# A change to a kernel

A Trainium2 kernel in Tile. Each change is traced through the code before it is run; then its result is given, and at the end why.

## The inputs

From the reference program:

~~~python
D_MODEL = 2048
BATCH = 1
SEQ = 256
DEPTH = 2
HEAD_DIM = 128
ROT_DIM = HEAD_DIM // 4
ROPE_THETA = 500000.0
NORM_EPS = 1e-6
D_FF = 4 * D_MODEL
D_PLE = 256
N_A_LAYERS = DEPTH // 2
N_B_LAYERS = DEPTH - N_A_LAYERS
QBLOCK = 128
NEG_INF = -1e30
FORCE_SCORE = 1e9
TINY = 1e-20
DILATED_GROUPS = ((128, 1), (512, 4), (2048, 16))
HEADS_PER_GROUP_A = D_MODEL // (2 * HEAD_DIM)
NSA_HEADS = D_MODEL // HEAD_DIM
NSA_KV_GROUPS = 4
CMP_LEN = 32
CMP_STRIDE = 16
CMP_HIDDEN = 2 * HEAD_DIM
SLC_LEN = 64
SLC_TOP_N = 16
WIN_LEN = 512
N_NSA_BRANCH = 3
kernel_name = "yoco_dilated_nsa_hybrid"
_drawn_inputs = setup_inputs
def setup_inputs(seed: int = 0) -> dict:
    key = jax.random.key(seed)
    ks = jax.random.split(key, 24)
    f32 = jnp.float32
    def nrm(k, shape, fan_in, scale=1.0):
        return jax.random.normal(k, shape, f32) * (scale * fan_in ** -0.5)
    def gain(k, shape):
        return 1.0 + 0.02 * jax.random.normal(k, shape, f32)
    GA = len(DILATED_GROUPS)
    a_in_cols = 3 * GA * HEADS_PER_GROUP_A * HEAD_DIM
    a_out_rows = HEADS_PER_GROUP_A * HEAD_DIM
    b_q_cols = NSA_HEADS * HEAD_DIM + N_NSA_BRANCH * NSA_HEADS
    kv_cols = 6 * NSA_KV_GROUPS * HEAD_DIM
    return {
        "x": jax.random.normal(ks[0], (BATCH, SEQ, D_MODEL), f32),
        "p": jax.random.normal(ks[1], (DEPTH, BATCH, SEQ, D_PLE), f32),
        "a_w_in": nrm(ks[2], (N_A_LAYERS, D_MODEL, a_in_cols), D_MODEL),
        "a_w_out": nrm(ks[3], (N_A_LAYERS, a_out_rows, D_MODEL), a_out_rows),
        "b_w_qg": nrm(ks[4], (N_B_LAYERS, D_MODEL, b_q_cols), D_MODEL),
        "b_w_out": nrm(ks[5], (N_B_LAYERS, NSA_HEADS * HEAD_DIM, D_MODEL), NSA_HEADS * HEAD_DIM),
        "kv_norm_g": gain(ks[6], (D_MODEL,)),
        "w_kv_shared": nrm(ks[7], (D_MODEL, kv_cols), D_MODEL),
        "cmp_pe_k": 0.1 * jax.random.normal(ks[8], (CMP_LEN, HEAD_DIM), f32),
        "cmp_w1_k": nrm(ks[9], (CMP_LEN * HEAD_DIM, CMP_HIDDEN), CMP_LEN * HEAD_DIM),
        "cmp_w2_k": nrm(ks[10], (CMP_HIDDEN, HEAD_DIM), CMP_HIDDEN, 2.0),
        "cmp_pe_v": 0.1 * jax.random.normal(ks[11], (CMP_LEN, HEAD_DIM), f32),
        "cmp_w1_v": nrm(ks[12], (CMP_LEN * HEAD_DIM, CMP_HIDDEN), CMP_LEN * HEAD_DIM),
        "cmp_w2_v": nrm(ks[13], (CMP_HIDDEN, HEAD_DIM), CMP_HIDDEN, 2.0),
        "attn_norm_g": gain(ks[14], (DEPTH, D_MODEL)),
        "mlp_norm_g": gain(ks[15], (DEPTH, D_MODEL)),
        "mlp_w1": nrm(ks[16], (DEPTH, D_MODEL, D_FF), D_MODEL),
        "mlp_w2": nrm(ks[17], (DEPTH, D_FF, D_MODEL), D_FF, 0.5),
        "ple_norm_g": gain(ks[18], (DEPTH, D_MODEL)),
        "ple_w_gate": nrm(ks[19], (DEPTH, D_MODEL, D_MODEL), D_MODEL),
        "ple_w_proj": nrm(ks[20], (DEPTH, D_PLE, D_MODEL), D_PLE, 0.5),
        "final_norm_g": gain(ks[21], (D_MODEL,)),
    }
def setup_inputs(seed=0):
    import zlib
    import numpy as np
    out = dict(_drawn_inputs(seed))
    spreads = {}
    factors = {'kv_norm_g': 6.148,
     'cmp_pe_k': 4.098,
     'attn_norm_g': 6.448,
     'mlp_norm_g': 3.634,
     'ple_norm_g': 64.0,
     'final_norm_g': 7.596,
     'cmp_pe_v': 8.0}
    for name, (base, spread) in spreads.items():
        noise = np.random.default_rng([zlib.crc32(name.encode()), seed]).standard_normal(out[name].shape)
        drawn = base * np.exp(spread * noise) if base else spread * noise
        out[name] = __import__('jax').numpy.asarray(drawn.astype(out[name].dtype))
    for name, factor in factors.items():
        out[name] = (out[name] * factor).astype(out[name].dtype)
    return out
~~~

## The kernel

This version passes the check below. Parts that the changes do not touch are left out, as marked.

~~~python
import math
from contextlib import ExitStack
import numpy as np
import concourse.bass as bass
import concourse.tile as tile
from concourse import mybir
from concourse._compat import with_exitstack
F32 = mybir.dt.float32
F32R = mybir.dt.float32r
AF = mybir.ActivationFunctionType
ALU = mybir.AluOpType
P = 128
D = 2048
T = 256
KT = D // P
DH = 128
EPS = 1e-6
SCALE = DH ** -0.5
NEG = -1e30
TINY = 1e-20
HA = 8
NGA = 3
HB = 16
GB = 4
NFB = 4
CH = 1024
ROPE_SWAP = [(j + 16) % 32 for j in range(32)]
DMA_AHEAD = 7
SPLIT_AHEAD = 3
RAW_BUFS, HI_BUFS, LO_BUFS = 4, 6, 5
G_ATTN, G_MLP, G_PLE, G_KV, G_FIN = 0, 2, 4, 6, 7
def f32(ap):
    return ap.bitcast(F32)
class Program:
    def __init__(self):
        self.steps, self.active, self.waiting, self.after = [], [], [], []
    def op(self, fn):
        self.steps.append((None, fn))
    def chunk(self, src, fn):
        self.steps.append((src, fn))
    def collect(self, fn):
        kept, self.steps = self.steps, []
        fn()
        got, self.steps = self.steps, kept
        return got
    def advance(self):
        started, self.waiting = self.waiting, []
        going = []
        for g in self.active + started:
            try:
                (self.after if next(g) == "tensor" else going).append(g)
            except StopIteration:
                pass
        self.active = going
    def finish_tensor(self):
        after, self.after = self.after, []
        for g in after:
            self.begin(g)
    def until(self, cond):
        for _ in range(100):
            if cond():
                return
            self.advance()
            self.finish_tensor()
        raise RuntimeError("a step waits for what no earlier step makes")
    def begin(self, g):
        try:
            next(g)
            self.active.append(g)
        except StopIteration:
            pass
    def run(self, load, copy, sub):
        srcs = [s for s, _ in self.steps if s is not None]
        raw, hi, lo = {}, {}, {}
        loaded = at = copied = subbed = 0
        for src, fn in self.steps:
            if src is None:
                g = fn()
                if g is not None:
                    self.begin(g)
                continue
            starting = at < KT // 2
            if starting:
                self.advance()
            ahead = max(0, min(SPLIT_AHEAD, at - KT // 2 + 2))
            while loaded < len(srcs) and loaded <= at + DMA_AHEAD:
                if loaded >= RAW_BUFS and loaded - RAW_BUFS >= subbed:
                    break
                raw[loaded] = load(loaded, srcs[loaded])
                loaded += 1
            while copied < loaded and copied <= at + ahead + (ahead > 0):
                hi[copied] = copy(raw[copied])
                copied += 1
            while subbed < copied and subbed <= at + ahead:
                lo[subbed] = sub(raw.pop(subbed), hi[subbed])
                subbed += 1
            if not starting:
                self.advance()
            self.waiting += fn(hi.pop(at), lo.pop(at)) or []
            self.finish_tensor()
            at += 1
        self.until(lambda: not self.active and not self.waiting)
@with_exitstack
def kernel_body(ctx: ExitStack, tc: tile.TileContext, a: dict, out: bass.AP):
    nc = tc.nc
    ctx.enter_context(tc.manual_schedule())
    prog = Program()
    const = ctx.enter_context(tc.tile_pool(name="const", bufs=1))
    xpool = ctx.enter_context(tc.tile_pool(name="x", bufs=1))
    stat = ctx.enter_context(tc.tile_pool(name="stat", bufs=2))
    tmp = ctx.enter_context(tc.tile_pool(name="tmp", bufs=2))
    xap = ctx.enter_context(tc.tile_pool(name="xa", bufs=KT))
    wpool = ctx.enter_context(tc.tile_pool(name="w", bufs=4))
    pspool = ctx.enter_context(tc.tile_pool(name="ps", bufs=1, space=bass.MemoryType.PSUM))
    cur = {}
    def open_pool(key):
        es = ExitStack()
        cur[key] = es.enter_context(tc.tile_pool(name=key, reuse_waits="tile", bufs=1))
        cur[key + "/es"] = es
    def close_pool(key):
        cur.pop(key)
        cur.pop(key + "/es").close()
    def bank():
        return pspool.tile([P, 512], F32, tag="mm", name="mm", bufs=4)
    def banks2():
        return pspool.tile([P, 2, 512], F32, tag="at", name="at", bufs=2)
    gains = const.tile([P, 8, KT], F32, name="gains")
    nc.sync.dma_start(gains, a["gains"])
    xp = [xpool.tile([P, 2 * T], F32, name=f"x{j}") for j in range(KT // 2)]
    x = [xp[k // 2][:, k % 2 * T:(k % 2 + 1) * T] for k in range(KT)]
    ones = const.tile([P, P], F32, name="ones")
    nc.vector.memset(ones, 1.0)
    ident = const.tile([P, P], F32, name="ident")
    ropeC = const.tile([32, T], F32, name="ropeC")
    ropeS = const.tile([32, T], F32, name="ropeS")
    pair = const.tile([P, 64], F32, name="pair")
    warm = const.tile([P, 1], F32, name="warm")
    nc.scalar.copy(warm, ones[:, :1])
    def load_x(j):
        nc.sync.dma_start(xp[j], a["xT"][:, j * 2 * T:(j + 1) * 2 * T])
    def load(n, src):
        t = wpool.tile([P, CH], F32, tag="raw", name="raw", bufs=RAW_BUFS)
        nc.sync.dma_start(t, src)
        if n < KT // 2 - 1:
            load_x(n + 1)
        return t
    def copy(t):
        hi = wpool.tile([P, CH], F32R, tag="hi", name="whi", bufs=HI_BUFS)
        nc.scalar.copy(hi, t)
        return hi
    def sub(t, hi):
        lo = wpool.tile([P, CH], F32R, tag="lo", name="wlo", bufs=LO_BUFS)
        nc.vector.tensor_sub(lo, t, f32(hi))
        return lo
    class Norm:
        def __init__(self):
            self.acc, self.n, self.done, self.r = None, 0, 0, None
        def square(self, k, eng=None):
            s = stat.tile([P, T], F32, tag="acc", name="acc") if self.n == 0 else \
                tmp.tile([P, T], F32, tag="sq", name="sq", bufs=3)
            if self.n == 0:
                self.acc = s
            if eng is None:
                nc.scalar.activation(s, x[k], AF.Square)
            else:
                eng.tensor_mul(s, x[k], x[k])
            self.n += 1
            return s
        def add(self, s, eng=None):
            if s is not self.acc:
                (eng or nc.vector).tensor_add(self.acc, self.acc, s)
            self.done += 1
        def column(self, parts):
            ps = banks2()[:, 0, :] if parity[0] else bank()
            for j in range(2):
                for i, p in enumerate(parts):
                    nc.tensor.matmul(ps[:, j:j + 1], p[:, j * P:(j + 1) * P], ones[:, :1],
                                     start=i == 0, stop=i == len(parts) - 1)
            return ps
        def root(self, ps):
            self.v, self.z = (stat.tile([P, 2], F32, tag=n, name=n) for n in ("sv", "sz"))
            nc.vector.tensor_scalar(self.v, ps[:, :2], 1.0 / D, EPS, op0=ALU.mult, op1=ALU.add)
            nc.scalar.activation(self.z, self.v, AF.Sqrt)
        def invert(self):
            v, z = self.v, self.z
            y, r = (stat.tile([P, 2], F32, tag=n, name=n) for n in ("sy", "col"))
            nc.vector.reciprocal(y, z)
            nc.vector.tensor_mul(z, y, y)
            nc.vector.scalar_tensor_tensor(z, z, -0.5, v, op0=ALU.mult, op1=ALU.mult)
            nc.vector.scalar_tensor_tensor(r, z, 1.5, y, op0=ALU.add, op1=ALU.mult)
            self.diag = stat.tile([P, T], F32, tag="diag", name="diag", bufs=1)
            for j in range(2):
                nc.vector.tensor_scalar_mul(self.diag[:, j * P:(j + 1) * P], ident, r[:, j:j + 1])
            self.col = r
        def spread(self, ps):
            nc.tensor.matmul(ps[:, 128:128 + T], ones, self.diag, start=True, stop=True)
            return ps[:, 128:128 + T]
        def factor(self, roped=False):
            while self.done < KT:
                yield
            yield "tensor"
            ps = self.column([self.acc])
            yield
            self.root(ps)
            yield
            self.invert()
            yield "tensor"
            rp = self.spread(ps)
            yield
            r = stat.tile([P, T], F32, tag="sr", name="sr", bufs=1)
            nc.scalar.copy(r, rp)
            if roped:
                yield
                self.rc = stat.tile([P, T], F32, tag="rc", name="rc", bufs=1)
                self.rs = stat.tile([32, T], F32, tag="rs", name="rs", bufs=1)
                nc.vector.tensor_mul(self.rs, r[:32, :], ropeS)
                nc.vector.tensor_copy(self.rc, r)
                nc.vector.tensor_mul(self.rc[:32, :], r[:32, :], ropeC)
            self.r = r
        @property
        def rb(self):
            return self.r
    def split_hi(k, gi):
        t = xap.tile([P, 2 * T], F32R, tag="xa", name="xa")
        nc.scalar.activation(t[:, :T], x[k], AF.Identity, scale=gains[:, gi, k:k + 1])
        return t
    def split_lo(t, k, gi):
        nc.vector.scalar_tensor_tensor(t[:, T:], x[k], gains[:, gi, k:k + 1], f32(t[:, :T]),
                                       op0=ALU.mult, op1=ALU.subtract)
    def split_x(k, gi, to):
        t = split_hi(k, gi)
        yield
        split_lo(t, k, gi)
        to[k] = t
    def renorm(k, gi, to, norm):
        t = split_hi(k, gi)
        s = norm.square(k)
        yield
        split_lo(t, k, gi)
        to[k] = t
        norm.add(s)
    def have(acts, k):
        prog.until(lambda: acts[k] is not None)
        return acts[k]
    def mm_tile(ps, hi, lo, col, rhs, first, last):
        nc.tensor.matmul(ps, hi[:, col:col + P], rhs, start=first, stop=False)
        nc.tensor.matmul(ps[:, :T], lo[:, col:col + P], rhs[:, :T], start=False, stop=last)
    def sum_halves(ps):
        s = tmp.tile([P, T], F32, tag="es", name="es", bufs=4)
        nc.scalar.copy(s, ps[:, :T])
        t = tmp.tile([P, T], F32, tag="et", name="et", bufs=7)
        nc.vector.tensor_add(t, ps[:, T:], s)
        return t
    parity = [0]
    def four_banks():
        parity[0] ^= 1
        if parity[0]:
            return [bank() for _ in range(4)]
        return [p[:, i, :] for p in (banks2(), banks2()) for i in range(2)]
    def delayed(g, n):
        for _ in range(n):
            yield
        yield from g
    def quad(src, nk, acts, done, hooks=None, single_ring=False, late=False):
        st = []
        for c in range(nk // 2):
            def step(hi, lo, c=c):
                if c == 0:
                    st.extend([bank() for _ in range(4)] if single_ring else four_banks())
                for i in range(2):
                    have(acts, 2 * c + i)
                for f in range(4):
                    for i in range(2):
                        k = 2 * c + i
                        mm_tile(st[f], hi, lo, i * 512 + f * P, acts[k], k == 0, k == nk - 1)
                if c < nk // 2 - 1:
                    return []
                return [delayed(done(f, st[f]), f // 2 if late else 0) for f in range(4)]
            prog.chunk(src(c), step)
            for fn in (hooks or {}).get(c, ()):
                prog.op(fn)
    def single(src, acts, done, mid=(), ring=bank, one_half=False):
        st = []
        for c in range(2):
            def step(hi, lo, c=c):
                if c == 0:
                    st.append(ring())
                for i in range(8):
                    k = 8 * c + i
                    if one_half:
                        xg, ps = have(acts, k), st[0][:, :T]
                        wh, wl = hi[:, i * P:(i + 1) * P], lo[:, i * P:(i + 1) * P]
                        nc.tensor.matmul(ps, wh, xg[:, :T], start=k == 0, stop=False)
                        nc.tensor.matmul(ps, wh, xg[:, T:], start=False, stop=False)
                        nc.tensor.matmul(ps, wl, xg[:, :T], start=False, stop=k == KT - 1)
                        continue
                    mm_tile(st[0], hi, lo, i * P, have(acts, k), k == 0, k == KT - 1)
                return [done(st[0])] if c else []
            prog.chunk(src(c), step)
            if c == 0:
                for fn in mid:
                    prog.op(fn)
    def token_major(src, acts, done, hooks=None, ring=bank):
        st = []
        for c in range(KT // 2):
            def step(hi, lo, c=c):
                if c == 0:
                    if ring is bank:
                        st.extend([bank(), bank()])
                    else:
                        b = banks2()
                        st.extend([b[:, 0, :], b[:, 1, :]])
                for i in range(2):
                    k = 2 * c + i
                    xg = have(acts, k)
                    wh, wl = hi[:, i * 512:(i + 1) * 512], lo[:, i * 512:(i + 1) * 512]
                    for j in range(2):
                        xh, xl = xg[:, j * P:(j + 1) * P], xg[:, T + j * P:T + (j + 1) * P]
                        nc.tensor.matmul(st[j], xh, wh, start=k == 0, stop=False)
                        nc.tensor.matmul(st[j], xl, wh, start=False, stop=False)
                        nc.tensor.matmul(st[j], xh, wl, start=False, stop=k == KT - 1)
                return [done(j, st[j]) for j in range(2)] if c == KT // 2 - 1 else []
            prog.chunk(src(c), step)
            for fn in (hooks or {}).get(c, ()):
                prog.op(fn)
    def to_head(ps, norm, dst, roped, mark, late=0):
        t = sum_halves(ps)
        for _ in range(1 + late):
            yield
        while norm.r is None:
            yield
        if callable(dst):
# ... lines 333 to 335 left out
        else:
            sh = tmp.tile([32, T], F32, tag="rsh", name="rsh", bufs=2)
# ... lines 338 to 341 left out
        mark()
    def split_to(dst, src):
        nc.scalar.copy(dst[:, :T], src)
        yield
        nc.vector.tensor_sub(dst[:, T:], src, f32(dst[:, :T]))
    def add_to_x(k, ps):
        nc.vector.tensor_add(x[k], ps[:, :T], x[k])
        nc.vector.tensor_add(x[k], ps[:, T:], x[k])
    def new_x():
        return [None] * KT
    def out_proj(src, nk, oT, gi, to, norm, hooks, single_ring):
        for q in range(4):
            def done(f, ps, q=q):
                add_to_x(4 * q + f, ps)
                yield
                yield from renorm(4 * q + f, gi, to, norm)
            quad(lambda c, q=q: src[q * (nk // 2) + c], nk, oT, done, hooks if q == 0 else None,
                 single_ring and q == 0, True)
            if q == 0 and single_ring:
                prog.op(lambda: parity.__setitem__(0, 1))
    def mlp(layer, xg, norm, to, norm2):
        for b in range(NFB):
            h = [None] * 16
            for q in range(4):
                def done(f, ps, q=q, h=h):
                    t = sum_halves(ps)
                    yield
                    while norm.r is None:
                        yield
                    nc.vector.scalar_tensor_tensor(t, t, 0.0, norm.rb, op0=ALU.max, op1=ALU.mult)
                    yield
                    nc.scalar.activation(t, t, AF.Square)
                    ht = cur["h"].tile([P, 2 * T], F32R, tag="h", name="h", bufs=20)
                    yield from split_to(ht, t)
                    h[4 * q + f] = ht
                base = layer * 128 + (b * 4 + q) * 8
                quad(lambda c, base=base: a["w1"][base + c], KT, xg, done,
                     {4: [norm.factor]} if b == 0 and q == 0 else None, late=True)
            for q in range(4):
                def done(f, ps, q=q, b=b):
                    k = 4 * q + f
                    add_to_x(k, ps)
                    if b == NFB - 1:
                        yield
                        yield from renorm(k, G_PLE + layer, to, norm2)
                base = layer * 128 + (b * 4 + q) * 8
                quad(lambda c, base=base: a["w2"][base + c], 16, h, done, late=True)
    def load_p(layer, to):
        for k in range(2):
            s = cur["h"].tile([P, T], F32, tag="ps", name="ps", bufs=2)
            nc.gpsimd.dma_start(s, a["pT"][layer][:, k * T:(k + 1) * T])
            t = cur["h"].tile([P, 2 * T], F32R, tag="pg", name="pg", bufs=2)
            yield
            yield from split_to(t, s)
            to[k] = t
    def ple(layer, pg, xg, norm, nxt, norm2, last):
        pj = [None] * KT
        def last_gate(ps):
            k = KT - 1
            prog.until(lambda: norm2.done == k)
            t = tmp.tile([P, T], F32, tag="et", name="et", bufs=7)
            nc.vector.tensor_mul(t, ps[:, :T], norm.rb)
            nc.scalar.activation(t, t, AF.Sigmoid)
            nc.scalar.activation(warm, ones[:, :1], AF.Sqrt)
            nc.vector.tensor_mul(t, t, pj[k])
            nc.vector.tensor_add(x[k], x[k], t)
            s = norm2.square(k, nc.vector)
            col = norm2.column([norm2.acc, s])
            norm2.root(col)
            nc.scalar.activation(x[k], x[k], AF.Identity, scale=gains[:, G_FIN, k:k + 1])
            norm2.invert()
            r = norm2.spread(col)
            for j in range(KT // 2):
                x2 = xp[j].rearrange("p (n t) -> p n t", t=T)
                nc.vector.tensor_mul(x2, x2, r[:, None, :].to_broadcast([P, 2, T]))
                (nc.sync, nc.scalar)[j % 2].dma_start(out[:, 2 * j * T:(2 * j + 2) * T], xp[j])
            return
            yield
        def gate_done(k, ps):
            t = sum_halves(ps)
            for _ in range(k % 4 // 2):
                yield
            while norm.r is None:
                yield
            nc.vector.tensor_mul(t, t, norm.rb)
            yield
            nc.scalar.activation(t, t, AF.Sigmoid)
            yield
            nc.vector.tensor_mul(t, t, pj[k])
            nc.vector.tensor_add(x[k], x[k], t)
            yield
            if last or k < 12:
                s = norm2.square(k)
                if last:
                    nc.scalar.activation(x[k], x[k], AF.Identity, scale=gains[:, G_FIN, k:k + 1])
                yield
                norm2.add(s)
            else:
                yield from renorm(k, G_KV, nxt, norm2)
        for q in range(4):
            def proj_done(f, ps, q=q):
                s = tmp.tile([P, T], F32, tag="es", name="es", bufs=4)
                nc.scalar.copy(s, ps[:, :T])
                t = cur["h"].tile([P, T], F32, tag="pj", name="pj", bufs=8)
                nc.vector.tensor_add(t, ps[:, T:], s)
                pj[4 * q + f] = t
                return
                yield
            quad(lambda c, q=q: a["w_proj"][layer * 4 + q], 2, pg, proj_done)
            hooks = {4: [norm.factor]} if q == 0 else {}
            if q == 3 and not last:
                for c in range(6):
                    hooks[c] = [lambda k=k: split_x(k, G_KV, nxt) for k in (2 * c, 2 * c + 1)]
            if q == 3 and last:
                for f in range(4):
                    single(lambda c, f=f: a["w_gl"][2 * f + c], xg,
                           (lambda ps, k=12 + f: gate_done(k, ps)) if f < 3 else last_gate,
                           ring=lambda: banks2()[:, 0, :], one_half=f == 3)
            else:
                quad(lambda c, q=q: a["w_gate"][layer * 32 + q * 8 + c], KT, xg,
                     lambda f, ps, q=q: gate_done(4 * q + f, ps), hooks)
    n_a0, n_m0, n_p0, n_b1, n_m1, n_p1, n_fin = (Norm() for _ in range(7))
    x_a0, x_m0, x_p0, x_kv, x_a1, x_m1, x_p1 = (new_x() for _ in range(7))
    def start0():
        load_x(0)
        open_pool("A")
        pa = cur["A"]
        cur["mA0"] = pa.tile([P, NGA * P], F32, name="mA0")
        cur["mA1"] = pa.tile([P, NGA * T], F32, name="mA1")
    def tables():
        nc.gpsimd.dma_start(ident, a["ident"])
        nc.vector.tensor_add(pair, ident[:, :64], ident[:, 64:])
        nc.gpsimd.dma_start(ropeC, a["ropeC"])
        nc.gpsimd.dma_start(ropeS, a["ropeS"])
        nc.gpsimd.dma_start(cur["mA0"], a["mA0"])
        nc.gpsimd.dma_start(cur["mA1"], a["mA1"])
    prog.op(start0)
    def start_x(k):
        yield from split_x(k, G_ATTN, x_a0)
        s = n_a0.square(k, nc.gpsimd)
        n_a0.add(s, nc.gpsimd)
    prog.op(lambda: start_x(0))
    prog.op(lambda: start_x(1))
    qk, va, ready = {}, {}, {}
    oT = [None] * HA
    def qk_done(h, i, ps):
        if i == 0:
            qk[h] = cur["A"].tile([P, 6 * T], F32, tag="qk", name="qk", bufs=2)
            ready[h] = 0
        def mark():
            ready[h] += 1
        yield from to_head(ps, n_a0, qk[h][:, i * T:(i + 1) * T], True, mark)
    def v_done(u, j, ps):
        if j == 0:
            va[u] = cur["A"].tile([P, 2, 512], F32, tag="va", name="va", bufs=3)
        while n_a0.r is None:
            yield
        nc.scalar.activation(va[u][:, j, :], ps, AF.Identity, scale=n_a0.col[:, j:j + 1])
        ready["v", u, j] = True
    sm = {}
    def a_scores(h):
        prog.until(lambda: ready.get(h) == 6)
        sb = banks2()
        flat, s0 = sb.rearrange("p a b -> p (a b)"), bank()
        for g in range(NGA):
            q, k = qk[h][:, g * T:(g + 1) * T], qk[h][:, (3 + g) * T:(4 + g) * T]
            nc.tensor.matmul(s0[:, g * P:(g + 1) * P], q[:, :P], k[:, :P], start=True, stop=True)
            nc.tensor.matmul(flat[:, g * T:(g + 1) * T], q[:, P:], k, start=True, stop=True)
        yield
        pa = cur["A"]
        p = pa.tile([P, NGA * (P + T)], F32, tag="p", name="p")
        s4 = pa.tile([P, 4], F32, tag="s4", name="s4", bufs=2)
        lo, parts = 0, []
        for j, (src, mask) in enumerate(((s0, cur["mA0"]), (flat, cur["mA1"]))):
            w = mask.shape[1]
            parts.append(p[:, lo:lo + w])
            nc.vector.tensor_tensor_reduce(out=parts[j], in0=src[:, :w], in1=mask, scale=-SCALE, scalar=3e38,
                                           op0=ALU.add, op1=ALU.min, accum_out=s4[:, j:j + 1])
            lo += w
        yield
        for j, d in enumerate(parts):
            nc.scalar.activation(d, d, AF.Exp, bias=s4[:, j:j + 1], scale=-1.0, accum_out=s4[:, 2 + j:3 + j])
        yield
        nc.vector.reciprocal(s4[:, 2:4], s4[:, 2:4])
        for j, d in enumerate(parts):
            nc.vector.tensor_scalar_mul(d, d, s4[:, 2 + j:3 + j])
        sm[h] = p
    def a_transpose(h):
        prog.until(lambda: h in sm)
        p = sm.pop(h)
        sb = banks2()
        flat, t0 = sb.rearrange("p a b -> p (a b)"), bank()
        w = NGA * P
        for g in range(NGA):
            nc.tensor.transpose(flat[:, g * T:g * T + P], p[:, g * P:(g + 1) * P], ident)
            nc.tensor.transpose(flat[:, g * T + P:(g + 1) * T], p[:, w + g * T:w + g * T + P], ident)
        for g in range(NGA):
            nc.tensor.transpose(t0[:, g * P:(g + 1) * P], p[:, w + g * T + P:w + (g + 1) * T], ident)
        yield
        pt = cur["A"].tile([P, NGA * (P + T)], F32, tag="pt", name="pt", bufs=2)
        nc.scalar.copy(pt[:, :NGA * T], flat[:, :NGA * T])
        nc.vector.tensor_copy(pt[:, NGA * T:], t0[:, :w])
        sm[h, "T"] = pt
    def a_pv(h, wide=False):
        units = {divmod(3 * h + g, 4)[0] for g in range(NGA)}
        prog.until(lambda: (h, "T") in sm and all(("v", u, 1) in ready for u in units))
        pt = sm.pop((h, "T"))
        pv = banks2()[:, 0, :] if wide else bank()
        for j in range(2):
            for g in range(NGA):
                u, c = divmod(3 * h + g, 4)
                v = va[u][:, j, c * P:(c + 1) * P]
                if j == 0:
                    nc.tensor.matmul(pv[:, :T], v, pt[:, g * T:(g + 1) * T], start=g == 0, stop=False)
                else:
                    nc.tensor.matmul(pv[:, P:T], v, pt[:, NGA * T + g * P:NGA * T + (g + 1) * P], start=False,
                                     stop=g == NGA - 1)
        yield
        o = cur["A"].tile([P, 2 * T], F32R, tag="oT", name="oT", bufs=HA)
        yield from split_to(o, pv[:, :T])
        oT[h] = o
    def v_unit(u, hooks=None, ring=bank):
        token_major(lambda c: a["w_v"][u * 8 + c], x_a0, lambda j, ps: v_done(u, j, ps), hooks, ring)
    v_unit(0, {**{c: [lambda k=k: start_x(k) for k in (2 * c + 2, 2 * c + 3)] for c in range(7)},
               7: [tables, lambda: n_a0.factor(True)]}, banks2)
    for h in range(HA):
        for i in range(6):
            single(lambda c, h=h, i=i: a["w_qk"][(h * 6 + i) * 2 + c], x_a0,
                   lambda ps, h=h, i=i: qk_done(h, i, ps),
                   [lambda h=h: a_scores(h - 1)] if h and i == 1 else
                   [lambda h=h: a_transpose(h - 1)] if h and i == 3 else ())
            if 0 < h < HA - 1 and i == 4:
                prog.op(lambda h=h: a_pv(h - 1))
        u = (1, 2, None, 3, 4, None, None, 5)[h]
# ... lines 576 to 589 left out
    def start1():
        while x_kv[KT - 1] is None or n_b1.r is None:
            yield
        close_pool("h")
# ... lines 594 to 599 left out
        kvt["vc"] = pb.tile([P, 2, GB * DH], F32R, name="vc")
        nc.gpsimd.memset(f32(kvt["vc"]), 0.0)
        kvt["m0"] = pb.tile([P, P], F32, name="m0")
        kvt["m1"] = pb.tile([P, T], F32, name="m1")
        kvt["mc"] = pb.tile([P, 2, 2, 16], F32, name="mc")
# ... lines 605 to 607 left out
        kvt["gs"] = pb.tile([P, 2, 64], F32, name="gs")
        for j in range(2):
            kvt["pc", j] = pb.tile([P, 2, P], F32, name=f"pc{j}")
            nc.gpsimd.memset(kvt["pc", j], 0.0)
        for n in ("w2_k", "w2_v"):
            zt[n] = pb.tile([P, 2, DH], F32, name=n)
            nc.gpsimd.dma_start(zt[n], a[n])
        for n in ("rcC", "rcS"):
            zt[n] = pb.tile([64, 32], F32, name=n)
# ... lines 617 to 619 left out
        for n in ("rk", "rv"):
            zt[n] = pc.tile([P, GB * T], F32, name=n)
        for j in range(2):
            zt["z", j] = pc.tile([P, 8, 2, GB, 16], F32R, name=f"z{j}")
            nc.gpsimd.memset(f32(zt["z", j]), 0.0)
        for n in ("pe_k", "pe_v"):
            zt[n] = pc.tile([P, 32], F32, name=n)
            nc.gpsimd.dma_start(zt[n], a[n])
    KW = 16 + 2 * T
    def k_or_o():
        return cur["O"].tile([P, 2 * KW], F32R, tag="ko", name="ko", bufs=HB // 2)
    def kt(g, part):
        return kvt["k", g][:, part * KW:(part + 1) * KW]
    def kt_blocks(g, part, i):
        return kt(g, part)[:, 16:].rearrange("p (j n t) -> p j n t", j=2, n=2)[:, :, i, :]
    def raw_quad(n, i, hooks=None):
        def done(f, ps):
            def mark():
                ready[n] = ready.get(n, 0) + 1
            yield from to_head(ps, n_b1, lambda: zt[n][:, f * T:(f + 1) * T], False, mark, f)
        quad(lambda c: a["w_kv"][i * 8 + c], KT, x_kv, done, hooks)
    def key_quad(n, i, which, hooks=None):
        def done(f, ps):
            t = tmp.tile([P, T], F32, tag="et", name="et", bufs=7)
            yield from to_head(ps, n_b1, t, True, lambda: None, 2 * f)
            t2 = t.rearrange("p (j t) -> p j t", j=2)
            yield
            nc.scalar.copy(kt_blocks(f, 0, which), t2)
            yield
            nc.vector.tensor_sub(kt_blocks(f, 1, which), t2, f32(kt_blocks(f, 0, which)))
            ready[n] = ready.get(n, 0) + 1
        quad(lambda c: a["w_kv"][i * 8 + c], KT, x_kv, done, hooks)
    def value_unit(n, i, hooks=None):
        def done(j, ps):
            col = n_b1.col[:, j:j + 1]
            if (n, 0) not in kvt:
                value_tiles(n, cur["S"])
            if j:
                nc.scalar.activation(kvt[n, 1], ps, AF.Identity, scale=col)
            else:
                v = kvt[n, 0]
                nc.scalar.activation(v[:, 0], ps, AF.Identity, scale=col)
                yield
                nc.vector.scalar_tensor_tensor(v[:, 1], ps, col, f32(v[:, 0]), op0=ALU.mult, op1=ALU.subtract)
            ready[n, j] = True
        token_major(lambda c: a["w_kv"][i * 8 + c], x_kv, done, hooks, banks2)
    def z_group(n, b):
        prog.until(lambda: ready.get("r" + n) == GB)
        raw, pe, z = zt["r" + n], zt["pe_" + n], zt["z", b % 2]
        zf = cur["C"].tile([P, GB, 15, 8], F32, tag="zf", name="zf", bufs=2)
        part = list(raw.ap[0])
        win = bass.AP(tensor=raw.tensor, offset=raw.offset + 8 * b, ap=[part, [T, GB], [16, 15], [1, 8]])
        for g in range(GB):
            nc.vector.tensor_add(zf[:, g], win[:, g],
# ... lines 674 to 676 left out
        for g in range(GB):
            nc.scalar.copy(h4[:, g], zf[:, g])
        yield
        for g in range(GB):
            nc.vector.tensor_sub(l4[:, g], zf[:, g], f32(h4[:, g]))
        ready["z", n, b] = True
    def compress(n, ring, then):
        st = []
        for c in range(8):
            def step(hi, lo, c=c):
                b = c // 2
                prog.until(lambda: ("z", n, b) in ready)
                z = zt["z", b % 2]
                if c == 0:
                    st.append(ring()[:, :256])
                for i in range(4):
                    zl = z[:, 4 * (c % 2) + i].rearrange("p a g n -> p (a g n)")
                    cols = slice(i * 256, (i + 1) * 256)
                    nc.tensor.matmul(st[0], zl, hi[:, cols], start=c == 0 and i == 0, stop=False)
                    nc.tensor.matmul(st[0], zl, lo[:, cols], start=False, stop=c == 7 and i == 3)
                return [gelu(n, st[0])] if c == 7 else []
            prog.chunk(a["w_c1"][(0 if n == "k" else 8) + c], step)
            if c % 2 == 1:
                m, b = (n, c // 2 + 2) if c < 5 else (then, c // 2 - 2)
                if m:
                    prog.op(lambda m=m, b=b: z_group(m, b))
    def gelu(n, ps):
        s = tmp.tile([P, T], F32, tag="et", name="et", bufs=7)
        nc.scalar.copy(s, ps)
        yield "tensor"
        y = bank()[:64, :256]
        nc.tensor.matmul(y, pair, s, start=True, stop=True)
        yield
        t = tmp.tile([64, T], F32, tag="et", name="et", bufs=7)
        u = tmp.tile([64, T], F32, tag="et", name="et", bufs=7)
# ... lines 712 to 724 left out
        uT = cur["B"].tile([P, P], F32, name="uT", tag="uT", bufs=2)
        nc.scalar.copy(uT, ps[:, :P])
        yield "tensor"
        yield from (comp_k(uT) if n == "k" else comp_v(uT))
    def comp_k(uT):
        ps = bank()
# ... lines 731 to 734 left out
        kc = cur["B"].tile([64, DH], F32, name="kc")
        nc.scalar.mul(kc, ps[:64, :DH], 0.5)
        yield
        w = cur["B"].tile([64, 32], F32, name="kcr")
# ... lines 739 to 746 left out
        for g in range(GB):
            nc.scalar.copy(kt(g, 0)[:, :16], ps[:, 16 * g:16 * g + 16])
        yield
        for g in range(GB):
            nc.vector.tensor_sub(kt(g, 1)[:, :16], ps[:, 16 * g:16 * g + 16], f32(kt(g, 0)[:, :16]))
        ready["kc"] = True
    def comp_v(uT):
        ps = bank()
        for g in range(GB):
            for k in range(2):
                nc.tensor.matmul(ps[:16, g * DH:(g + 1) * DH], uT[:, k * 64 + 16 * g:k * 64 + 16 * g + 16],
                                 zt["w2_v"][:, k, :], start=k == 0, stop=k == 1)
        yield
        v = kvt["vc"]
        nc.scalar.mul(v[:16, 0], ps[:16, :], 0.5)
        yield
        nc.vector.scalar_tensor_tensor(v[:16, 1], ps[:16, :], 0.5, f32(v[:16, 0]), op0=ALU.mult, op1=ALU.subtract)
        ready["vc"] = True
    def zipped(one, two):
        for i in range(max(len(one), len(two))):
            prog.steps += one[i] if i < len(one) else []
            prog.steps += two[i] if i < len(two) else []
    def by_chunk(steps):
        out = []
        for s in steps:
            if s[0] is not None:
                out.append([])
            out[-1].append(s)
        return out
    def both(f, g):
        zipped(by_chunk(prog.collect(f)), by_chunk(prog.collect(g)))
# ... lines 778 to 785 left out
    def value_tiles(n, pool):
        kvt[n, 0] = pool.tile([P, 2, GB * DH], F32R, name=n + "0")
        kvt[n, 1] = pool.tile([P, GB * DH], F32, name=n + "1")
    def start_heads():
        close_pool("C")
        open_pool("S")
    prog.op(start_heads)
    def pt_tile():
        return cur["S"].tile([P, 6 * T], F32R, tag="pt", name="pt", bufs=1)
    def q_tile():
        return cur["S"].tile([P, 2 * T], F32R, tag="qT", name="qT", bufs=1)
    def gates(hi, lo):
        def go():
            hi3, lo3 = (f32(t).rearrange("p (k c) -> p k c", c=64) for t in (hi, lo))
            w = []
            for t in (pt_tile(), q_tile()):
                t4 = t.rearrange("p (k a c) -> p k a c", a=2, c=64)
                k0 = len(w)
                w += [t[:, k * P:(k + 1) * P] for k in range(t4.shape[1])]
                nc.scalar.copy(t4[:, :, 0, :], hi3[:, k0:len(w)])
                nc.vector.tensor_copy(t4[:, :, 1, :], lo3[:, k0:len(w)])
            yield "tensor"
# ... lines 808 to 825 left out
    def q_done(h, ps):
        t = tmp.tile([P, T], F32, tag="et", name="et", bufs=7)
        sh = tmp.tile([32, T], F32, tag="rsh", name="rsh", bufs=2)
        nc.vector.tensor_mul(t, ps[:, :T], n_b1.rc)
        nc.vector.stream_shuffle(sh, ps[:32, :T], ROPE_SWAP)
        nc.vector.tensor_mul(sh, sh, n_b1.rs)
        nc.vector.tensor_add(t[:32, :], t[:32, :], sh)
        yield
        d = q_tile()
        nc.scalar.copy(d[:, :T], t)
        nc.vector.tensor_sub(d[:, T:], t, f32(d[:, :T]))
        qT[h] = d
    def b_scores(h, ring=bank):
        prog.until(lambda: h in qT and "kc" in ready)
        g = h // 4
        q = qT.pop(h)
        first = ring()
        if ring is not bank:
            first = first[:, 0, :]
        sc = banks2().rearrange("p a b -> p (a b)")
# ... lines 846 to 854 left out
        p = ps.tile([P, 3 * T], F32, tag="p", name="p", bufs=2)
        nm = ps.tile([P, 6], F32, tag="nm", name="nm", bufs=3)
        sums = ps.tile([P, 3, 2], F32, tag="sums", name="sums", bufs=3)
        ce = ps.tile([P, 32], F32, tag="ce", name="ce", bufs=3)
# ... lines 859 to 861 left out
        parts = ((0, ce[:, :16], first[:, :16], kvt["mc"][:, 0, 0, :]),
# ... lines 863 to 866 left out
                 (5, two(p[:, 2 * T:]), late[:, :, 1, :], two(kvt["m1"])))
        for i, dst, src, mask in parts:
            nc.vector.tensor_tensor_reduce(out=dst, in0=src, in1=mask, scale=-SCALE, scalar=3e38,
                                           op0=ALU.add, op1=ALU.min, accum_out=nm[:, i:i + 1])
        yield
        sums2 = sums.rearrange("p b j -> p (b j)")
        for i, dst, src, mask in parts:
            nc.scalar.activation(dst, dst, AF.Exp, bias=nm[:, i:i + 1], scale=-1.0,
                                 **({"accum_out": sums2[:, i:i + 1]} if i > 1 else {}))
        yield
        while "gs" not in ready:
# ... lines 878 to 890 left out
    def b_transpose(h):
        prog.until(lambda: ("b", h) in sm)
        p = sm.pop(("b", h))
        pc = kvt["pc", h % 2]
        tr = banks2().rearrange("p a b -> p (a b)")
        for i, src in enumerate((p[:, :P], p[:, T:T + P], p[:, P:T], p[:, 2 * T:2 * T + P],
                                 pc[:, 0, :], pc[:, 1, :], p[:, T + P:2 * T], p[:, 2 * T + P:])):
            nc.tensor.transpose(tr[:, i * P:(i + 1) * P], src, ident)
        yield
        pt = pt_tile().rearrange("p (b a t) -> p b a t", b=3, a=2)
        pl = cur["S"].tile([P, T], F32, tag="pl", name="pl", bufs=1)
        early = tr[:, :3 * T].rearrange("p (b t) -> p b t", b=3)
        nc.scalar.copy(pt[:, :, 0, :], early)
        nc.scalar.copy(pl, tr[:, 3 * T:])
        yield
        nc.vector.tensor_sub(pt[:, :, 1, :], early, f32(pt[:, :, 0, :]))
# ... lines 907 to 909 left out
    def b_pv(h, wide=False):
        prog.until(lambda: ("bT", h) in sm and "vc" in ready)
        g = h // 4
        pt, pl = sm.pop(("bT", h))
        pv = (banks2()[:, 0, :] if wide else bank())[:, :T]
        c = slice(g * DH, (g + 1) * DH)
        for b, v in enumerate((kvt["vs", 0], kvt["vw", 0], kvt["vc"])):
            for vp, pp in ((0, 0), (0, 1), (1, 0)):
                nc.tensor.matmul(pv, v[:, vp, c], pt[:, b, pp, :], start=b == vp == pp == 0,
                                 stop=b == 2 and vp == 1)
            if b < 2:
                nc.tensor.matmul(pv[:, P:], kvt[("vs", "vw")[b], 1][:, c], pl[:, b * P:(b + 1) * P],
# ... lines 922 to 928 left out
    for h in range(HB):
        mid = [lambda h=h: b_pv(h - 4)] if h >= 4 else []
        if h >= 3:
            mid.append(lambda h=h: b_transpose(h - 3))
# ... lines 933 to 946 left out
    ple(1, p1, x_p1, n_p1, None, n_fin, True)
    prog.run(load, copy, sub)
    close_pool("h")
def _quads(w):
    k, n = w.shape
    return w.reshape(k // 256, 2, P, n // 512, 512).transpose(3, 0, 2, 1, 4).reshape(-1, P, CH)
def _singles(w):
    n = w.shape[1] // P
    return w.reshape(2, 8, P, n, P).transpose(3, 0, 2, 1, 4).reshape(-1, P, CH)
def _feature_major(v):
    k = v.shape[1]
    return v.T.reshape(k // P, P, -1).transpose(1, 0, 2).reshape(P, -1)
def _tables():
# ... lines 960 to 962 left out
    def cs(pos):
        ang = pos.astype(f)[:, None] * inv[None, :]
        c, s = np.cos(ang).astype(f), np.sin(ang).astype(f)
        return np.concatenate([c, c], 1), np.concatenate([-s, s], 1)
# ... lines 967 to 969 left out
    c, s = cs(np.tile(cmp_pos, GB))
# ... lines 971 to 983 left out
def _layout(i):
    a = dict(_tables())
    a["xT"] = _feature_major(i["x"][0])
    a["pT"] = np.stack([_feature_major(i["p"][l, 0]) for l in range(2)])
    gains = [i["attn_norm_g"][0], i["attn_norm_g"][1], i["mlp_norm_g"][0], i["mlp_norm_g"][1],
             i["ple_norm_g"][0], i["ple_norm_g"][1], i["kv_norm_g"], i["final_norm_g"]]
    a["gains"] = np.stack([g.reshape(KT, P).T for g in gains], 1)
    w = i["a_w_in"][0].reshape(D, 3, NGA, HA, DH)
    a["w_qk"] = _singles(w[:, :2].transpose(0, 3, 1, 2, 4).reshape(D, -1))
# ... lines 993 to 1002 left out
    gate = np.concatenate([qg[:, HB * DH:], np.zeros((D, 64 - 3 * HB), np.float32)], 1)
    a["w_g"] = gate.reshape(KT, P, 64).transpose(1, 0, 2).reshape(P, CH)
    a["w_oB"] = _quads(i["b_w_out"][0])
    a["w_c1"] = np.concatenate([i[n].reshape(8, 4, P, 256).transpose(0, 2, 1, 3).reshape(8, P, CH)
                                for n in ("cmp_w1_k", "cmp_w1_v")])
    for n in ("k", "v"):
# ... lines 1009 to 1011 left out
def kernel(**inputs):
# ... lines 1013 to 1019 left out
    args = {n: nc.dram_tensor(f"in_{n}", v.shape, _mybir.dt.from_np(v.dtype), kind="ExternalInput").ap()
            for n, v in laid.items()}
    out = nc.dram_tensor("out_0", (P, KT * T), F32, kind="ExternalOutput").ap()
# ... lines 1023 to 1028 left out
~~~

## The check

Each version is built for the chip and then run in the instruction-level simulator with its race detector on. The run must end, and the outputs must be finite and agree with the reference within bounds. A version can fail by a data race, a semaphore race, a deadlock, NaN or inf, wrong values, a read of memory that it has not written, or a refusal by the build. The simulator fills memory that was never written with NaN and refuses most reads of bytes that still belong to an earlier tile. Tile gives a tile its slot at its first write; tiles of one tag take their slots in the order in which the code first writes them, while other ready work may be reordered; a deadlock over slots is found when the kernel is built.

## Change 1, to the kernel above

~~~diff
--- before.py
+++ after.py
@@ -89,10 +89,10 @@
                 raw[loaded] = load(loaded, srcs[loaded])
                 loaded += 1
             while copied < loaded and copied <= at + ahead + (ahead > 0):
-                hi[copied] = copy(raw[copied])
+                hi[copied] = copy(copied, raw[copied])
                 copied += 1
             while subbed < copied and subbed <= at + ahead:
-                lo[subbed] = sub(raw.pop(subbed), hi[subbed])
+                lo[subbed] = sub(subbed, raw.pop(subbed), hi[subbed])
                 subbed += 1
             if not starting:
                 self.advance()
@@ -125,7 +125,7 @@
     def banks2():
         return pspool.tile([P, 2, 512], F32, tag="at", name="at", bufs=2)
     gains = const.tile([P, 8, KT], F32, name="gains")
-    nc.sync.dma_start(gains, a["gains"])
+    nc.scalar.dma_start(gains, a["gains"])
     xp = [xpool.tile([P, 2 * T], F32, name=f"x{j}") for j in range(KT // 2)]
     x = [xp[k // 2][:, k % 2 * T:(k % 2 + 1) * T] for k in range(KT)]
     ones = const.tile([P, P], F32, name="ones")
@@ -136,21 +136,27 @@
     pair = const.tile([P, 64], F32, name="pair")
     warm = const.tile([P, 1], F32, name="warm")
     nc.scalar.copy(warm, ones[:, :1])
-    def load_x(j):
-        nc.sync.dma_start(xp[j], a["xT"][:, j * 2 * T:(j + 1) * 2 * T])
+    def load_x(j, half=None):
+        c = slice(0, 2 * T) if half is None else slice(half * T, (half + 1) * T)
+        nc.sync.dma_start(xp[j][:, c], a["xT"][:, j * 2 * T:(j + 1) * 2 * T][:, c])
     def load(n, src):
         t = wpool.tile([P, CH], F32, tag="raw", name="raw", bufs=RAW_BUFS)
-        nc.sync.dma_start(t, src)
+        for c in pieces(n):
+            nc.sync.dma_start(t[:, c], src[:, c])
         if n < KT // 2 - 1:
             load_x(n + 1)
         return t
-    def copy(t):
+    def pieces(n):
+        return [slice(0, CH // 2), slice(CH // 2, CH)] if n == 0 else [slice(0, CH)]
+    def copy(n, t):
         hi = wpool.tile([P, CH], F32R, tag="hi", name="whi", bufs=HI_BUFS)
-        nc.scalar.copy(hi, t)
+        for c in pieces(n):
+            nc.scalar.copy(hi[:, c], t[:, c])
         return hi
-    def sub(t, hi):
+    def sub(n, t, hi):
         lo = wpool.tile([P, CH], F32R, tag="lo", name="wlo", bufs=LO_BUFS)
-        nc.vector.tensor_sub(lo, t, f32(hi))
+        for c in pieces(n):
+            nc.vector.tensor_sub(lo[:, c], t[:, c], f32(hi)[:, c])
         return lo
     class Norm:
         def __init__(self):
@@ -463,7 +469,8 @@
     n_a0, n_m0, n_p0, n_b1, n_m1, n_p1, n_fin = (Norm() for _ in range(7))
     x_a0, x_m0, x_p0, x_kv, x_a1, x_m1, x_p1 = (new_x() for _ in range(7))
     def start0():
-        load_x(0)
+        load_x(0, 0)
+        load_x(0, 1)
         open_pool("A")
         pa = cur["A"]
         cur["mA0"] = pa.tile([P, NGA * P], F32, name="mA0")
~~~

### Trace

1. The hunks in the diff's order.
   - `run`: `copy` and `sub` get the chunk index as first argument; the slots are unchanged.
   - `gains`: its DMA moves from `nc.sync` to `nc.scalar`; tile [128, 8, 16] F32, pool `const`.
   - `load_x`: gains `half=None`, a column slice `c` on both the SBUF and the DRAM side of `xp[j]`.
   - `load`: loops over `pieces(n)`; tag `raw`, 4 slots.
   - `pieces`: two slices of 512 columns for `n == 0`, otherwise one slice of 1024.
   - `copy` and `sub`: loop over the same slices; tags `hi` (6 slots) and `lo` (5 slots).
   - `start0`: `load_x(0)` becomes `load_x(0, 0)` and `load_x(0, 1)`.
   - No PSUM bank, hand-written semaphore, tile shape or pool size is touched.

2. Call signatures. `prog.run(load, copy, sub)` is the printed caller that passes these functions. `copy(copied, raw[copied])` meets `def copy(n, t)`, and `sub(subbed, raw.pop(subbed), hi[subbed])` meets `def sub(n, t, hi)`. `load(loaded, srcs[loaded])` is unchanged. Does any name fail to resolve, since `pieces` is defined below `load`? It is a closure name of `kernel_body`, looked up when `load` runs, and `load` runs only inside `prog.run` at the end of the body. The name is bound by then.

3. The index of the piece. Do `load`, `copy` and `sub` see the same number for one chunk? All three counters start at 0 by `loaded = at = copied = subbed = 0` and index the dicts directly. Chunk 0 is therefore split in all three, chunks 1 onward in none. A middle chunk, 40, gets `[slice(0, 1024)]`, which covers the whole [128, 1024] tile. The last chunk does the same, and each list covers all columns with no gap: 0 to 512 and 512 to 1024 for chunk 0.

4. Shapes of the split. The first chunk comes from `v_unit(0, ...)`, the first chunk-producing call in the printed order, whose source is `a["w_v"][u * 8 + c]`. The layout line of `w_v` is left out, but the whole chunk was copied to a [128, 1024] tile by `nc.sync.dma_start(t, src)`. Slicing `src[:, c]` takes 512 columns of a two-dimensional source against `t[:, c]` of [128, 512]. Each row is 2048 bytes and contiguous on the SBUF side. Nothing runs past the row.

5. `f32(hi)[:, c]`. Is a slice after a bitcast legal here? `f32` returns `ap.bitcast(F32)`, and F32R and F32 elements are both 4 bytes, so column 512 means byte 2048 in both views. The view that comes out is an access pattern: `gates` calls `.rearrange` on `f32(t)` and then slices the result. The operand at column 512 starts at a multiple of 4, so the element alignment rule that the Trainium skill states under SBUF holds.

6. Dependencies of chunk 0. DMA A writes `raw` columns 0 to 511 and DMA B writes columns 512 to 1023, disjoint bytes on the sync queue. The Trainium skill says in its DMA page that two DMAs on one queue may complete in any order. Does a reader rely on that order? The ACT copy of piece 0 reads only what A wrote, the copy of piece 1 only what B wrote, and each read after a DMA write receives its own semaphore wait from the tile access history. `tensor_sub` of piece 0 reads `t[:, :512]` and the hi columns just written by ACT, so it waits on A and on the first copy. Piece 1 pairs with B and the second copy.

7. Readers downstream. In `token_major`, `wh, wl = hi[:, i * 512:(i + 1) * 512], ...` splits exactly at column 512. For i = 0 the matmuls read piece 0 of hi and lo; for i = 1 they read piece 1. No matmul operand straddles an unwritten column, and both pieces are issued before `fn(hi.pop(at), lo.pop(at))` runs for chunk 0. The written dtype stays F32R from ACT and from VectorE, so the matmul sees the same rounded values.

8. Slot turnover. With `RAW_BUFS` 4, chunk 4 takes the slot of chunk 0. `run` breaks while `loaded - RAW_BUFS >= subbed`; for loaded = 4 it needs subbed of at least 1. At `at` = 0, `starting` is true and `ahead` is `max(0, min(3, 0 - 8 + 2))` = 0, so chunks 0 to 3 load, one chunk is copied and one subtracted. At `at` = 1, subbed is 1, so chunk 4 loads. Its release waits on every accessor of the first tile: two DMAs, two copies, two subtractions, all issued earlier. Each engine's extra instruction precedes the waiting DMA in the code, so no cycle over slots arises. The hi and lo tiles of chunk 0 get their slots at their first piece, and the second piece writes the same tile.

9. `load_x(0, 0)` and `load_x(0, 1)`. With `T` = 256, c is 0 to 256 and then 256 to 512. The DRAM expression takes columns 0 to 512 of `xT` and then the same c. `x[0]` is `xp[0][:, 0:256]` and `x[1]` is `xp[0][:, 256:512]`, so each DMA fills one list entry exactly. `load(n)` calls `load_x(n + 1)` for n = 0 to 6 with `half=None`, giving c = 0 to 512 for `xp[1]` through `xp[7]`. All eight pairs are written once, before `start_x(k)` for their k is begun: `start_x(0)` and `start_x(1)` follow `start0`, while k = 2 and 3 are hooked behind chunk 0, whose `load(0)` has issued `load_x(1)`.

10. `gains` on the ACT queue. Is the DMA legal there? It is a plain F32 copy; the Trainium skill assigns such copies to SP or ACT, and the final output already alternates `(nc.sync, nc.scalar)`. The first reader is `split_hi` on ACT with `scale=gains[:, 0, 0:1]`. Issue from ACT does not by itself order ACT's read of the landed data, but `gains` is a tracked tile and the read carries a wait on the DMA's completion. The DMA is issued before `warm` and waits for nothing on chip, so ACT's later wait can be met. `split_lo` on VectorE waits on the same completion. Semaphores are assigned by the framework, for SP and ACT alike; the change adds only ordinary DMAs to that accounting.

11. Values and space. The copy, the subtraction and the loads are elementwise, so halves give the same bits. No tile is added or enlarged, so no space total changes.

12. Weighing. No fault was found. The riskiest access is the second half of chunk 0, read by ACT, VectorE and TensorE after a separate DMA; it is closed by `for c in pieces(n)` using the same slices in `load`, `copy` and `sub`, with tracked dependencies per region. The next riskiest, `gains` read on the engine that issued its DMA, is closed by the tile's completion wait. The forecast is that the version passes.

Verdict before the run: it passes the check (chance of passing: 95 in 100).

### Result

The version passed the check.

## Why change 1 passed

A near version read memory that it had not written, or went out of bounds:

~~~text
RuntimeError: Attempt to read data for sbuf tensor x0_80 (id: 7) accessed memory that's uninitialized
~~~

From that version to this one:

~~~diff
--- before.py
+++ after.py
@@ -144,6 +144,4 @@
         for c in pieces(n):
             nc.sync.dma_start(t[:, c], src[:, c])
-            if n == 0 and c.start == 0:
-                load_x(0, 1)
         if n < KT // 2 - 1:
             load_x(n + 1)
@@ -473,4 +471,5 @@
     def start0():
         load_x(0, 0)
+        load_x(0, 1)
         open_pool("A")
         pa = cur["A"]
~~~

The most fragile point is the second half of `xp[0]`, because `x[1]` is `xp[0][:, 256:512]`. Steps run in list order: `prog.op(start0)`, `prog.op(lambda: start_x(0))`, `prog.op(lambda: start_x(1))`, then chunk 0. For an op, `run` calls `self.begin(g)`, whose `next(g)` at once runs `split_hi(1, G_ATTN)`, an ACT read of `x[1]`. `load(0, ...)` is reached only at the first chunk step, after both ops.

In the passing version `load_x(0, 0)` and `load_x(0, 1)` both stand in `start0`, so both halves are written in program order before either read, and the tracked tile gives the reader its wait.

The near version issued `load_x(0, 1)` inside `load` when `n == 0 and c.start == 0`. Its DMA then came after the read in program order, and a dependency tracker cannot make a read wait for a write traced later. The message names tensor `x0_80`, which fits `name=f"x{j}"` with j = 0. It does not name the reader; `split_hi(1, G_ATTN)` is the likely one.

The rule, read before its write in trace order, comes from the code and the message. The second halves of chunk 0 are safe because `load`, `copy` and `sub` share `pieces(n)`.

The trace in hindsight. The forecast was right. Step 9 decided it: it assigned `x[0]` and `x[1]` to the two half loads and noted that `start_x(0)` and `start_x(1)` follow `start0`. Recounted: at `at` = 0 chunks 0 to 3 load and one is copied and subtracted, chunk 4 loads at `at` = 1, and `load_x(n + 1)` covers j = 1 to 7. Step 12 ranked chunk 0's second half and `gains` as riskiest; the near version broke on `x[1]` instead, a point step 9 had already closed. The pass settles, for the simulator, the sliced operands and the `gains` load from ACT. Step 4 noted that the layout of `w_v` is left out. A chip run is not run.

To carry over. When a load is split into parts or moved into a later callback, list the steps in the order they are begun and check that each part's DMA is issued before the first reader of that part, including a generator's first `next`.
